# A change to a kernel

A Trainium2 kernel in Tile. Each change is traced through the code before it is run; then its result is given, and at the end why.

## The inputs

From the reference program:

~~~python
D_MODEL = 2048
BATCH = 1
SEQ = 256
DEPTH = 1
CTX_LEN = 256
GRID_W = 64
D_CONV = D_MODEL // 2
CONV_WIDTH = 31
CONV_PAD = (CONV_WIDTH - 1) // 2
D_HGRN = D_MODEL // 2
HGRN_HEAD_DIM = 128
HGRN_HEADS = D_HGRN // HGRN_HEAD_DIM
HGRN_CHUNK = 64
D_FF = 4 * D_MODEL
N_MOD = 6
EPS = 1e-6
D_IN = 5 * D_HGRN + 2 * D_CONV + 2 * D_MODEL
kernel_name = 'hybrid_conformer_hgrn2_diffusion_block'
_drawn_inputs = setup_inputs
def setup_inputs(seed: int = 0) -> dict:
    key = jax.random.key(seed)
    ks = jax.random.split(key, 24)
    f32 = jnp.float32
    def nrm(k, shape, scale):
        return jax.random.normal(k, shape, f32) * scale
    def gain(k, shape):
        return 1.0 + 0.05 * jax.random.normal(k, shape, f32)
    return {
        'x': nrm(ks[0], (BATCH, SEQ, D_MODEL), 1.0),
        'c': nrm(ks[1], (BATCH, D_MODEL), 1.0),
        'ctx': nrm(ks[2], (BATCH, CTX_LEN, D_MODEL), 1.0),
        'c_ctx': nrm(ks[3], (D_MODEL,), 1.0),
        'w_mod': nrm(ks[4], (DEPTH, D_MODEL, N_MOD * D_MODEL), 0.5 * D_MODEL ** -0.5),
        'b_mod': nrm(ks[5], (DEPTH, N_MOD * D_MODEL), 0.02),
        'norm_pre_mix': gain(ks[6], (DEPTH, D_MODEL)),
        'norm_post_mix': gain(ks[7], (DEPTH, D_MODEL)),
        'norm_pre_mlp': gain(ks[8], (DEPTH, D_MODEL)),
        'norm_post_mlp': gain(ks[9], (DEPTH, D_MODEL)),
        'w_in': nrm(ks[10], (DEPTH, D_MODEL, D_IN), D_MODEL ** -0.5),
        'conv_dw_w': nrm(ks[11], (DEPTH, CONV_WIDTH, D_CONV), CONV_WIDTH ** -0.5),
        'conv_dw_b': nrm(ks[12], (DEPTH, D_CONV), 0.02),
        'conv_ln_g': gain(ks[13], (DEPTH, D_CONV)),
        'conv_ln_b': nrm(ks[14], (DEPTH, D_CONV), 0.02),
        'conv_pw_w': nrm(ks[15], (DEPTH, D_CONV, D_MODEL), D_CONV ** -0.5),
        'hgrn_lb_logits': nrm(ks[16], (2, DEPTH + 1, D_HGRN), 0.5),
        'hgrn_norm_g': gain(ks[17], (DEPTH, D_HGRN)),
        'hgrn_out_w': nrm(ks[18], (DEPTH, D_HGRN, D_MODEL), D_HGRN ** -0.5),
        'w_out': nrm(ks[19], (DEPTH, D_MODEL, D_MODEL), D_MODEL ** -0.5),
        'mlp_w1': nrm(ks[20], (DEPTH, D_MODEL, D_FF), D_MODEL ** -0.5),
        'mlp_w2': nrm(ks[21], (DEPTH, D_FF, D_MODEL), D_FF ** -0.5),
    }
def setup_inputs(seed=0):
    import zlib
    import numpy as np
    out = dict(_drawn_inputs(seed))
    spreads = {}
    factors = {'ctx': 5.557,
     'c_ctx': 6.981,
     'norm_pre_mix': 3.022,
     'norm_post_mix': 3.584,
     'norm_pre_mlp': 3.554,
     'norm_post_mlp': 3.82,
     'conv_dw_b': 20.792,
     'conv_ln_g': 23.655,
     'conv_ln_b': 61.48,
     'hgrn_lb_logits': 6.371,
     'hgrn_norm_g': 5.442}
    for name, (base, spread) in spreads.items():
        noise = np.random.default_rng([zlib.crc32(name.encode()), seed]).standard_normal(out[name].shape)
        drawn = base * np.exp(spread * noise) if base else spread * noise
        out[name] = __import__('jax').numpy.asarray(drawn.astype(out[name].dtype))
    for name, factor in factors.items():
        out[name] = (out[name] * factor).astype(out[name].dtype)
    return out
~~~

## The kernel

This version passes the check below. Parts that the changes do not touch are left out, as marked.

~~~python
import collections
from contextlib import ExitStack
import numpy as np
import concourse.bass as bass
import concourse.tile as tile
from concourse import mybir
F32 = mybir.dt.float32
F32R = mybir.dt.float32r
I32 = mybir.dt.int32
U8 = mybir.dt.uint8
AF = mybir.ActivationFunctionType
ALU = mybir.AluOpType
P = 128
T = 256
D = 2048
KT = D // P
DH = 1024
NH = 8
CW = 31
PAD = 15
GW = 64
ROWS = T // GW
EPS = 1e-6
TW = 1024
PAGE = 1024
NPAGE = 30
AHEAD = 4
LAST = 3
FIRST = 3
END = 6
WARM = 28
PB = 4
LIVE = 3
RAWS = 5
KP = 12
WHOLE = 2
FETCH = 13
_PACK = [("c", 16), ("cc", 16), ("bmod", 96), ("g_pm", 16), ("g_pl", 16),
         ("dww", 8 * CW), ("dwb", 8), ("lng", 8), ("lnb", 8), ("lbl", 32), ("hng", 8), ("ident", 128)]
_OFF = {}
# ... lines 41 to 44 left out
NPACK = _o
LEVELS = (1, 2, 4, 8, 16, 32)
class Stream:
    def __init__(self, kn):
        self.kn = kn
        self.items = []
        self.done = 0
        self.behind = []
        self.ready = collections.deque()
        self.raws = collections.deque()
        self.dma = None
    def add(self, ap, paged=False):
        self.items.append((ap, None, paged))
    def add_whole(self, ap, paged=False):
        self.items.append((ap, "whole", paged))
    def add_gemv(self, ap, fn):
        self.items.append((ap, fn, False))
    def fetch(self):
        ap, fn, paged = self.items[self.done + len(self.raws)]
        kn = self.kn
        if fn == "whole" and paged:
            raw = kn.page(F32, "rawpage")[:, :TW]
        else:
            raw = kn.wp.tile([P, TW], F32, name="raw", tag="raw", bufs=RAWS)
        with ExitStack() as after:
            if kn.queued is not None and self.dma is not None:
                after.enter_context(kn.tc.issue_after(self.dma.ins))
            self.dma = kn.nc.sync.dma_start(raw, ap)
        self.raws.append(raw)
    def fetch_to(self, n):
        while len(self.raws) < n:
            out = [fn == "whole" and paged for _, fn, paged in self.items[self.done:self.done + len(self.raws) + 1]]
            if out.count(False) > RAWS or out.count(True) > FETCH - RAWS:
                return
            self.fetch()
    def whole(self):
        self.fetch_to(1)
        self.done += 1
        return self.raws.popleft()
    def prepare(self, behind=()):
# ... lines 85 to 87 left out
        raw = self.raws.popleft()
# ... lines 89 to 96 left out
        else:
            hi = kn.wp.tile([P, TW], F32R, name="whi", tag="whi", bufs=AHEAD)
            lo = kn.wp.tile([P, TW], F32R, name="wlo", tag="wlo", bufs=AHEAD)
# ... lines 100 to 108 left out
    def next(self, ahead=AHEAD):
        while len(self.ready) < ahead and self.done < len(self.items):
            self.prepare()
        while ahead > 1 and self.done < len(self.items) and self.items[self.done][1] is not None:
            self.prepare()
        return self.ready.popleft()
class Kernel:
    def __init__(self, ctx, tc, a, out):
# ... lines 117 to 120 left out
        self.wp = ctx.enter_context(tc.tile_pool(name="wp", bufs=1))
        self.pg = ctx.enter_context(tc.tile_pool(name="pg", bufs=1))
        self.sp = ctx.enter_context(tc.tile_pool(name="sp", bufs=1))
        self.cp = ctx.enter_context(tc.tile_pool(name="cp", bufs=1))
        self.dr = ctx.enter_context(tc.tile_pool(name="dr", bufs=1, space=bass.MemoryType.DRAM))
        self.ps = ctx.enter_context(tc.tile_pool(name="ps", bufs=1, space=bass.MemoryType.PSUM))
# ... lines 127 to 131 left out
    def push(self, gen):
        self.bg.append(gen)
        return gen
    def pump(self, us):
        self.credit = max(self.credit, min(self.credit + us, 2.5))
        for gen in list(self.bg)[:LIVE]:
            while self.credit > 0:
                try:
                    with self.tc.issue_after(self.los[-2].ins):
                        cost = next(gen)
                except StopIteration:
                    self.bg.remove(gen)
                    break
                if cost is None:
                    break
                self.credit -= cost
    def finish(self, gen):
        while gen in self.bg:
            self.credit = 100.0
            self.pump(0.0)
        self.credit = 0.0
    def pe(self, fn, *args, **kw):
        with ExitStack() as after:
            if self.queued:
                after.enter_context(self.tc.issue_after(self.queued[-1]))
            ins = fn(*args, **kw)
        if self.queued is not None:
            self.queued.append(ins.ins)
        return ins
    def page(self, dt, name):
        return self.pg.tile([P, PAGE], dt, name=name, tag="page", bufs=NPAGE)
    def bank(self):
        return self.ps.tile([P, 512], F32, name="bank", tag="bank", bufs=8)
    def small(self, n, name):
        if n <= T:
            return self.sp.tile([P, T], F32, name=name, tag="t1", bufs=7)[:, :n]
        if n <= 512:
            return self.sp.tile([P, 512], F32, name=name, tag="t2", bufs=5)[:, :n]
        return self.page(F32, name)[:, :n]
    def at(self, pages, b, n=1):
        return pages[b // PB][:, (b % PB) * T:(b % PB + n) * T]
    def pages(self, n, dt, name):
        return [self.page(dt, f"{name}{j}") for j in range(n)]
    def parts(self, n, name):
        pages = [self.page(F32R, f"{name}{j}") for j in range(n // 2)]
        return [pages[b // 2][:, (b % 2) * 512:(b % 2 + 1) * 512] for b in range(n)]
    def operand(self, parts):
        return lambda k: (parts[k][:, :T], parts[k][:, T:], parts[k])
    def split_parts(self, src, parts, b, n):
        for j in range(n):
            self.split(src[:, j * T:(j + 1) * T], parts[b + j][:, :T], parts[b + j][:, T:])
    def total(self, acc, out):
        t = self.small(T, "terms")
        self.nc.scalar.copy(out=t, in_=acc[:, T:])
        self.nc.vector.tensor_tensor(out, acc[:, :T], t, op=ALU.add)
    def totals(self, accs, out):
        for j, acc in enumerate(accs):
            self.total(acc, out[:, j * T:(j + 1) * T])
        return out
    def split(self, src, hi, lo):
        return self.nc.scalar.activation(out=hi, in_=src, func=AF.Copy), self.nc.vector.tensor_tensor(lo, src, hi.bitcast(F32), op=ALU.subtract)
    def mm3(self, out, w, x, first, last):
        mm = self.nc.tensor.matmul
        self.pe(mm, out, w[0], x[0], start=first, stop=False)
        self.pe(mm, out, w[0], x[1], start=False, stop=False)
        self.pe(mm, out, w[1], x[0], start=False, stop=last)
    def mm2(self, bank, w, x, ks, nk):
        nc = self.nc
        cut = lambda i: slice(i * P, (i + 1) * P)
        for i, k in enumerate(ks):
            nc.tensor.matmul(bank, w[0][:, cut(i)], x(k)[2], start=(k == 0), stop=False)
        for i, k in enumerate(ks):
            nc.tensor.matmul(bank[:, T:], w[1][:, cut(i)], x(k)[0], start=False, stop=(k == nk - 1))
    def mm3r(self, out, x, w, first, last):
        mm = self.nc.tensor.matmul
        self.pe(mm, out, x[0], w[0], start=first, stop=False)
        self.pe(mm, out, x[0], w[1], start=False, stop=False)
        self.pe(mm, out, x[1], w[0], start=False, stop=last)
    def blocks(self, n, x, nk, evac, us, group=2, first=0):
        for b0 in range(first, first + n, group):
            accs = []
            for j in range(group):
                accs.append(self.bank())
                for h in range(nk // 8):
                    hi, lo = self.stream.next()
                    self.mm2(accs[j], (hi, lo), x, range(8 * h, 8 * h + 8), nk)
                    if h < nk // 8 - 1 or j < group - 1:
                        self.pump(us)
            evac(b0, accs)
            self.pump(us)
    def tokens(self, x, evac, us, end=False, nk=KT, groups=2, pairs=False, pre=None, halves=False, begin=None, turnwise=False, keep=False):
        order = [(tb, j) for j in range(2) for tb in range(2)] if pairs else [(tb, j) for tb in range(2) for j in range(2)]
        def banks(g):
            accs = [self.bank() for _ in range(4)]
            def part(w, k, tb, j):
                xh, xl = x(k)[:2]
                t, c = slice(tb * P, (tb + 1) * P), slice(j * 512, (j + 1) * 512)
                self.mm3r(accs[2 * tb + j], (xh[:, t], xl[:, t]), (w[0][:, c], w[1][:, c]), k == 0, k == (nk - END if end and g == groups - 1 and halves and (tb, j) == order[-1] else nk) - 1)
            return accs, part
# ... lines 231 to 290 left out
    def cut(self, pages, tb, c):
        return pages[2 * tb + c // 2][:, (c % 2) * 512:(c % 2 + 1) * 512]
    def squares(self, out, src):
        junk = self.small(src.shape[-1], "junk")
        self.nc.scalar.activation(out=junk, in_=src, func=AF.Square, accum_out=out)
    def squares2(self, out, src):
        junk = self.small(512, "junk")
        h = src.shape[-1] // 2
        self.nc.scalar.activation(out=junk[:, :h], in_=src[:, :h], func=AF.Square, accum_out=out[:, 0:1])
        s = src[:, h:]
        self.nc.vector.scalar_tensor_tensor(junk[:, h:], s, 1.0, s, op0=ALU.mult, op1=ALU.mult, accum_out=out[:, 1:2])
    def rstd_tok(self, parts):
        r = self.cp.tile([P, 1], F32, name="rtok", tag="rtok", bufs=4)
        self.summed = self.nc.vector.tensor_reduce(r, parts, axis=mybir.AxisListType.X, op=ALU.add)
        return r, *self.rstd(r, r, 1.0 / D)
    def rstd(self, ms, out, scale):
        nc = self.nc
        sqrt = nc.scalar.activation(out=out, in_=ms, func=AF.Sqrt, scale=scale, bias=self.eps)
        return sqrt, nc.vector.reciprocal(out=out, in_=out)
    def run(self):
        nc, a = self.nc, self.a
        pack = self.cp.tile([P, NPACK], F32, name="pack")
# ... lines 313 to 315 left out
        self.ones = self.cp.tile([P, P], F32, name="ones")
        nc.vector.memset(self.ones, 1.0)
        self.ones_r = self.cp.tile([P, P], F32R, name="ones_r")
        nc.scalar.copy(out=self.ones_r, in_=self.ones)
        self.grow, self.grow_gen = {}, {}
        self.mean = self.cp.tile([P, P], F32, name="mean")
        nc.vector.memset(self.mean, 1.0 / DH)
        self.eps = self.cp.tile([P, 1], F32, name="eps")
        nc.vector.memset(self.eps, EPS)
        self.vp = []
        self.modv = self.cp.tile([P, 2 * KT], F32, name="modv")
        self.dot = self.cp.tile([P, 64], F32, name="dot")
# ... lines 328 to 331 left out
        sc = self.cp.tile([P, 32], F32, name="silu_c")
# ... lines 333 to 337 left out
        self.lb = self.cp.tile([P, 16], F32, name="lb")
        self.lbm = self.cp.tile([P, 16], F32, name="lbm")
        mx = self.cp.tile([P, 16], F32, name="lb_mx")
        e2 = self.cp.tile([P, 32], F32, name="lb_e")
# ... lines 342 to 376 left out
        def gemv(n):
            for _ in range(n):
                if gq:
                    st.add_gemv(*gq.popleft())
        def w_in(b):
            for h in range(2):
                st.add(a["wi1"][2 * b + h])
# ... lines 384 to 408 left out
        def w1(q):
            for b in range(32):
                st.add(a["w1"][q * 32 + b], paged=q == 0 and 0 < b < FIRST)
                if b % 6 == 5:
                    gemv(1)
        def w2(q):
            for b in range(32):
                st.add(a["w2"][q * 32 + (b // 8 % 2 * 2 + b // 16) * 8 + b % 8], paged=q == 3 and 32 - END <= b < 32 - LAST)
                if b % 6 == 5:
                    gemv(1)
# ... lines 419 to 426 left out
        r4 = self.cp.tile([P, 4], F32, name="r4")
        first = self.cp.tile([P, 1], F32, name="first")
        ssq0 = self.cp.tile([P, 8], F32, name="ssq0")
# ... lines 430 to 438 left out
                self.pe(nc.tensor.transpose, out=ps[:, n * P:(n + 1) * P], in_=sc[:, i * KT + k:i * KT + k + 1].broadcast_to([P, P]), identity=v["ident"])
            nc.scalar.copy(out=srow[:, i * 512:(i + 1) * 512], in_=ps)
        st.fetch_to(FETCH)
        def block(k):
            return xT[k // 2][:, k % 2 * 512:(k % 2 + 1) * 512]
        def turn_inputs():
            junk = [self.page(F32, "junk")[:, :TW] for i in range(2)]
            square = [None, None]
            for h in range(2):
                for i in range(2):
# ... lines 449 to 454 left out
                    for k in range(8 * h, 8 * h + 8, 2):
                        ps = self.bank()
                        for j in range(2):
                            o = (k + j) % 8 * P
                            for tb in range(2):
                                self.pe(nc.tensor.transpose, out=ps[:, j * T + tb * P:j * T + (tb + 1) * P], in_=xt[i][2 * tb + h][:, o:o + P], identity=v["ident"])
                        o = xT[k // 2].rearrange("p (j i t) -> p i j t", j=2, i=2)[:, 1 - i]
                        pv = ps.rearrange("p (j t) -> p j t", j=2)
# ... lines 463 to 465 left out
                        else:
                            with self.tc.issue_after(square[1].ins):
                                self.last = nc.scalar.copy(out=o, in_=pv)
            nc.vector.tensor_reduce(r4, ssq0.rearrange("p (t n) -> p t n", n=2), axis=mybir.AxisListType.X, op=ALU.add)
            self.rstd(r4, r4, 1.0 / D)
            self.warm(16)
            ps = self.bank()
            for i in range(2):
                for tb in range(2):
                    o = (1 - i) * T + tb * P
                    self.pe(nc.tensor.transpose, out=ps[:, o:o + P], in_=r4[:, 2 * i + tb:2 * i + tb + 1].broadcast_to([P, P]), identity=v["ident"])
            nc.vector.tensor_copy(rrow, ps)
        def normed(k, *behind):
            x = block(k)
            with ExitStack() as after:
                for ins in behind:
                    after.enter_context(self.tc.issue_after(ins.ins))
                self.last3 = nc.vector.tensor_tensor(x, x, rrow, op=ALU.mult)
        def hx(i):
            return self.operand(hparts[i])
        A = self.cp.tile([P, 2 * KT], F32, name="A")
        Av = A.rearrange("p (i k) -> p i k", i=2)
        B = self.cp.tile([P, 2 * KT], F32, name="B")
# ... lines 489 to 491 left out
        def both(k):
            pg = hp[k].rearrange("p (i s t) -> p s i t", i=2, s=2)
            return pg[:, 0], pg[:, 1]
        fq = collections.deque()
        bias1 = self.cp.tile([P, KT], F32, name="bias1")
# ... lines 497 to 510 left out
        def gates(accs):
            e = self.page(F32, "fg")
            for d, acc in enumerate(accs):
                o = e[:, 2 * d * T:2 * (d + 1) * T]
                if d:
                    o = bass.AP(o.tensor, o.offset + T, [o.ap[0], [-T, 2], [1, T]])
                    acc = acc.rearrange("p (i t) -> p i t", i=2)
                nc.scalar.activation(out=o, in_=acc, func=AF.Sigmoid)
            return e
        forget = forget()
        def modulate(k, ps, part):
            row = self.small(T, "row")
            with ExitStack() as after:
                for ins in self.last2[:1] if k else ():
                    after.enter_context(self.tc.issue_after(ins.ins))
                self.last = nc.scalar.copy(out=row, in_=ps)
            yield
            pt = self.bank()
            for j in range(2):
                self.pe(nc.tensor.transpose, out=pt[:, j * P:(j + 1) * P], in_=row[:, j * P:(j + 1) * P], identity=v["ident"])
            cols = self.small(4, "cols")
            with ExitStack() as after:
                if part is not None:
                    after.enter_context(self.tc.issue_after(self.last5.ins))
                nc.vector.tensor_reduce(cols.rearrange("p (j i) -> p j i", i=2), pt[:, :T].rearrange("p (j g f) -> p j f g", j=2, g=4)[:, :, 0:2, :],
                                        axis=mybir.AxisListType.X, op=ALU.add)
            a_, b_ = cols[:, 0:2], cols[:, 2:4]
# ... lines 538 to 559 left out
        def sums(k, *behind):
            if k < WHOLE:
                return None
            part = self.cp.tile([P, 4], F32, name="part", tag="part", bufs=2)
            st.fetch_to(FETCH)
            w = st.whole()
            for n in range(2):
                s = w[:, n * 512:(n + 1) * 512]
                for i in range(2):
                    o = s if i else self.small(512, "junk")
                    with ExitStack() as after:
                        for ins in behind:
# ... lines 572 to 575 left out
        def parts(q, *behind, lo=()):
            st.behind = [behind]
            st.prepare(lo)
            q.append(st.ready.popleft())
# ... lines 580 to 625 left out
        for _ in values:
            pass
        for _ in forget:
            pass
        self.queued = None
        masks = self.cp.tile([P, 6 * 64], U8, name="masks")
        mi = self.page(I32, "masks_in")[:, :6 * 64]
        with self.tc.issue_after(st.dma.ins):
            nc.sync.dma_start(mi, a["masks"])
        self.load_row(0)
        nc.vector.tensor_copy(masks, mi)
        self.masks = masks.rearrange("p (l t) -> p l t", l=6)
        hlat = hx(0)
        for _ in self.values(1, hx, st.next, vb):
            pass
        self.qp = self.pages(2, F32, "q")
        def ev_q(b, accs):
            acc = self.totals(accs, self.small(512, "sum"))
            sg = self.small(512, "sg")
            nc.scalar.activation(out=sg, in_=acc, func=AF.Sigmoid)
            nc.vector.scalar_tensor_tensor(self.at(self.qp, b, 2), acc, P ** -0.5, sg, op0=ALU.mult, op1=ALU.mult)
        self.blocks(8, hlat, KT, ev_q, 1.2)
        self.on = []
        self.osq = self.cp.tile([P, 2 * NH], F32, name="osq")
        self.ended = 0
        heads = []
        for h in range(NH):
            accs = []
            for d in range(2 * (h > 0)):
                accs.append(self.bank())
                for hf in range(2):
                    hi, lo = st.next()
                    for k8 in range(8):
                        k = 8 * hf + k8
                        s = slice(k8 * P, (k8 + 1) * P)
                        self.mm3(accs[d], (hi[:, s], lo[:, s]), both(k), k == 0, k == KT - 1)
                        if k8 == 3 or k8 == 7 and (d, hf) != (1, 1):
                            self.pump(1.95)
            e = gates(accs) if h else self.fg0
            heads.append(self.push(self.head(h, e, self.vp[h // 4])))
            if h > 2:
                self.finish(heads[h - 3])
            self.pump(1.95)
        cgp = self.pages(2, F32, "cg")
        def ev_cg(b, accs):
            acc = self.totals(accs, self.at(cgp, b, 2))
            nc.scalar.activation(out=acc, in_=acc, func=AF.Sigmoid)
        self.blocks(8, hlat, KT, ev_cg, 1.1)
        uh = self.pages(2, F32, "uh")
        uv = self.page(F32, "uv")
        RW = GW + 2 * PAD
        uhv = []
        for u in uh:
            nc.gpsimd.memset(u[:, :2 * ROWS * RW], 0.0)
            uhv += [u[:, j * ROWS * RW:(j + 1) * ROWS * RW].rearrange("p (r w) -> p r w", r=ROWS) for j in range(2)]
        uvv = uv[:, :4 * T].rearrange("p (b t) -> p b t", b=4)
        def ev_cv(b, accs):
            acc = self.totals(accs, self.small(512, "sum"))
            sg = self.at(cgp, b, 2)
            if b < 4:
                for j in range(2):
                    nc.vector.tensor_tensor(uhv[b + j][:, :, PAD:PAD + GW], acc[:, j * T:(j + 1) * T].rearrange("p (r w) -> p r w", r=ROWS),
                                            sg[:, j * T:(j + 1) * T].rearrange("p (r w) -> p r w", r=ROWS), op=ALU.mult)
            else:
                nc.vector.tensor_tensor(uvv[:, b - 4:b - 2, :], acc.rearrange("p (b t) -> p b t", b=2), sg.rearrange("p (b t) -> p b t", b=2), op=ALU.mult)
        self.blocks(8, hlat, KT, ev_cv, 1.1)
        self.rp, self.cv = hparts[1][:NH], hparts[1][NH:]
        conv = self.push(self.conv(uhv, uvv))
        self.sg = self.pages(2, F32, "silu_g")
        def ev_g(tb, c, acc):
            s = self.sg[tb][:, c * 512:(c + 1) * 512]
            nc.scalar.activation(out=s, in_=acc, func=AF.Sigmoid)
            nc.vector.tensor_tensor(s, acc, s, op=ALU.mult)
        self.tokens(hlat, ev_g, 1.3, groups=1)
        for j in range(2):
            heads.append(self.push(self.readout(j)))
        gp = [[None] * 4, [None] * 4]
        def ev_gate(i):
            def ev(tb, c, acc):
                if c % 2 == 0:
                    gp[i][2 * tb + c // 2] = self.page(F32, "gate")
                nc.scalar.activation(out=self.cut(gp[i], tb, c), in_=acc, func=AF.Sigmoid)
            return ev
        self.tokens(hlat, ev_gate(0), 1.3)
        self.tokens(hlat, ev_gate(1), 1.3)
        for g in heads:
            self.finish(g)
        def ev_ho(tb, c, acc):
            y = self.cut(gp[1], tb, c)
            nc.vector.tensor_tensor(y, acc, y, op=ALU.mult)
        self.tokens(self.operand(self.rp), ev_ho, 1.3, nk=8)
        self.finish(conv)
        zh, zl = self.pages(4, F32R, "zh"), self.pages(4, F32R, "zl")
        def ev_pw(tb, c, acc):
            z, y = self.cut(gp[0], tb, c), self.cut(gp[1], tb, c)
            nc.vector.tensor_tensor(z, acc, z, op=ALU.mult)
            nc.vector.tensor_tensor(z, z, y, op=ALU.add)
        def turn_z():
            for k in range(0, KT, 2):
                ps = self.bank()
                for j in range(2):
                    o = (k + j) % 8 * P
                    for tb in range(2):
                        nc.tensor.transpose(out=ps[:, j * T + tb * P:j * T + (tb + 1) * P], in_=gp[0][2 * tb + k // 8][:, o:o + P], identity=v["ident"])
                self.split(ps, self.at(zh, k, 2), self.at(zl, k, 2))
                yield
        zturn = turn_z()
        def pre_pw(g, k):
            for _ in range(2 * (g == 1 and k > 2)):
                next(zturn)
        def pre_wo(g, k):
            if g == 0 and 2 < k < 7:
                next(zturn)
            if g == 0 and 7 < k < 12:
                j = k - 8
                with self.tc.issue_after(self.los[-1].ins):
                    nc.gpsimd.dma_start(xr[j][:, :TW], a["x"][(j // 2) * P:(j // 2 + 1) * P, (j % 2) * TW:(j % 2 + 1) * TW])
        self.tokens(self.operand(self.cv), ev_pw, 1.3, nk=8, pairs=True, pre=pre_pw)
        xr = self.pages(4, F32, "xr")
        yp = self.pages(4, F32, "y")
        mv = self.modv.rearrange("p (i k) -> p i k", k=KT)
        ssq = self.cp.tile([P, 9], F32, name="ssq")
        def gain_row(i, c):
            self.finish(self.grow_gen[i, c // 2])
            return self.grow[i, c // 2][:, (c % 2) * 512:(c % 2 + 1) * 512]
        ssq2 = self.cp.tile([P, 4], F32, name="ssq2")
        sx, sxy, syy = (self.cp.tile([P, n], F32, name=f"s{n}{m}") for m, n in enumerate((4, 4, 5)))
        A2 = self.cp.tile([P, KT], F32, name="A2")
        def gained(tb, c, acc):
            nc.vector.tensor_tensor(self.cut(yp, tb, c), acc, gain_row(0, c), op=ALU.mult)
        less, more = (self.cp.tile([P, 1], F32, name=f"sxx{n}") for n in range(2))
        def square(out, src):
            nc.vector.scalar_tensor_tensor(self.small(src.shape[-1], "junk"), src, 1.0, src, op0=ALU.mult, op1=ALU.mult, accum_out=out)
        def ev_wo(tb, c, acc):
            x, y, q = self.cut(xr, tb, c), self.cut(yp, tb, c), ssq[:, 4 * tb + c:4 * tb + c + 1]
# ... lines 761 to 795 left out
        def dot(x, y, c):
            return nc.vector.scalar_tensor_tensor(self.small(512, "junk"), y, 2.0, x, op0=ALU.mult, op1=ALU.mult, accum_out=sxy[:, c:c + 1])
        def scale(tb, i, r, s=slice(0, 512)):
            return nc.vector.tensor_scalar(out=self.cut(yp, tb, i)[:, s], in0=self.cut(xr, tb, i)[:, s], scalar1=r, scalar2=None, op0=ALU.mult)
        def total(parts):
            out = self.cp.tile([P, 1], F32, name="total", tag="total", bufs=4)
            return out, nc.vector.tensor_reduce(out, parts, axis=mybir.AxisListType.X, op=ALU.add)
        def ev_last(x, y, q, acc):
# ... lines 804 to 814 left out
            t, u = (self.cp.tile([P, 1], F32, name=f"u{n}") for n in range(2))
# ... lines 816 to 818 left out
            r2 = self.cp.tile([P, 1], F32, name="r2")
            nc.scalar.activation(out=r2, in_=u, func=AF.Sqrt, scale=1.0 / D, bias=more)
            nc.vector.reciprocal(out=r2, in_=r2)
            d2, d12 = (self.small(P, f"diag{n}") for n in range(2))
            made = [nc.scalar.activation(out=d2, in_=v["ident"], func=AF.Copy, scale=r2),
                    nc.vector.tensor_scalar(out=d12, in0=v["ident"], scalar1=r, scalar2=r2, op0=ALU.mult, op1=ALU.mult)]
            self.diags = d2, d12
            def add(i, s, scaled=True):
                x1 = self.cut(xr, 1, i)[:, s]
                nc.vector.scalar_tensor_tensor(x1, self.cut(yp, 1, i)[:, s], r, x1, op0=ALU.mult, op1=ALU.add)
                return scaled and scale(1, i, r2, s)
# ... lines 830 to 841 left out
        def up(q):
            def ev(tb, c, acc):
                if c % 2 == 0:
                    self.hidden[tb] = self.page(F32, "turned")
                r = self.small(512, "relu")
                nc.scalar.activation(out=r, in_=acc, func=AF.Relu)
                sq = self.small(512, "rsq")
                nc.scalar.activation(out=sq, in_=r, func=AF.Square)
                self.turn_blocks(self.hidden[tb], c % 2, sq)
                if (tb, c % 2) == (1, 1):
                    turns.setdefault(q, []).append(self.push(self.turn_hidden(hid, q, list(self.hidden))))
            self.hidden = [None, None]
            self.tokens(h2x, ev, 1.4, groups=2 if q else 1, keep=True)
            self.finish(turns[q][0])
        def gained2(yp, tb, c, s=slice(0, 512)):
            nc.vector.tensor_tensor(self.cut(yp, tb, c)[:, s], self.cut(y2, tb, c)[:, s], gain_row(1, c)[:, s], op=ALU.mult)
        def down(q):
            uh_, ul_ = hid[q]
            def pre(g, k):
                if (g, k) == (1, 6):
                    self.finish(turns[q][1])
            def ev(tb, c, acc):
                y = self.cut(y2, tb, c)
                if q == 0:
                    nc.scalar.copy(out=y, in_=acc)
                    return
                end = (tb, c) == (1, 3) and q == 3
# ... lines 869 to 894 left out
                            nc.tensor.matmul(ps, v["ident"], x1[:, s], start=True, stop=False)
# ... lines 896 to 912 left out
    def first_up(self, y, x, A, B, h2):
        nc, st = self.nc, self.stream
        ident = self.v["ident"]
# ... lines 916 to 918 left out
        def load(k, *behind, lo=()):
            st.behind = [behind] if behind else []
            st.prepare(lo)
            ws[k] = st.ready.popleft()
        def put(o, k, tb):
            return self.pe(nc.tensor.transpose, out=o, in_=y[2 * tb + k // 8][:, k % 8 * P:(k % 8 + 1) * P], identity=ident)
        def high(k, tb, ps):
            a, b = cols(k)
            return nc.scalar.activation(out=h2[k][:, toks[tb]], in_=ps, func=AF.Identity, scale=a, bias=b)
        def low(k, tb, t):
            return nc.vector.tensor_tensor(h2[k][:, T:][:, toks[tb]], t, h2[k][:, toks[tb]].bitcast(F32), op=ALU.subtract)
        def full(ps, k):
            a, b = cols(k)
            t = self.small(ps.shape[-1], "turned")
            return t, nc.scalar.activation(out=t, in_=ps, func=AF.Identity, scale=a, bias=b)
        def mm(k, tb, j, term):
            x_, w_ = ((0, 0), (0, 1), (1, 0))[term]
            self.pe(nc.tensor.matmul, accs[tb][j], h2[k][:, x_ * T:(x_ + 1) * T][:, toks[tb]], ws[k][w_][:, j * 512:(j + 1) * 512],
                    start=(k == 0 and term == 0), stop=(k == KT - 1 and term == 2))
        def row(k, tb, terms=(0, 1, 2)):
            for j in range(2):
                for term in terms:
                    mm(k, tb, j, term)
# ... lines 942 to 1033 left out
        for tb in range(2):
            for j in range(2):
                r = self.small(512, "relu")
                nc.scalar.activation(out=r, in_=accs[tb][j], func=AF.Relu)
                sq = self.small(512, "rsq")
                nc.scalar.activation(out=sq, in_=r, func=AF.Square)
                self.turn_blocks(self.hidden[tb], j, sq)
    def split_at(self, src, parts, t):
        return self.split(src, parts[:, t], parts[:, T:][:, t])
    def turn_blocks(self, page, j, src):
        out = page[:, :TW].rearrange("p (j b r) -> p b j r", j=4, b=8)[:, 4 * j:4 * j + 4]
        self.nc.vector.transpose(out=out, in_=src.rearrange("p (b j r) -> p b j r", b=4, j=4))
    def turn_hidden(self, hid, q, pages):
        nc = self.nc
        parts = hid.setdefault(q, ([], []))
        back = []
        for tb in range(2):
            back.append(self.swapped(pages[tb]))
        for _ in range(10):
            yield None
# ... lines 1054 to 1056 left out
        for tb in range(2):
            for n in range(2):
                src = back[tb].rearrange("p (i b r) -> p b i r", i=4, b=8)[:, PB * n:PB * n + PB]
                hi, lo = (pages[n][:, :TW].rearrange("p (b t i r) -> p b t i r", b=PB, t=2, i=4)[:, :, tb] for pages in new)
                with self.tc.issue_after(self.his[-1].ins):
                    self.split(src, hi, lo)
            yield 1.4
    def warm(self, n=WARM):
        ps = self.bank()
        for _ in range(n):
            self.pe(self.nc.tensor.matmul, ps[:, :P], self.ones_r, self.ones_r, start=True, stop=True)
    def swapped(self, page):
        nc = self.nc
        there = self.dr.tile([P, TW], F32, name="there", tag="there", bufs=4)
        nc.gpsimd.dma_start(there, page[:, :TW])
        back = self.page(F32, "back")[:, :TW]
        for j in range(4):
            nc.gpsimd.dma_start(back[32 * j:32 * j + 32].rearrange("c (i f) -> c i f", i=4),
                                there[:, j * T:(j + 1) * T].rearrange("(i c) f -> c i f", i=4))
        return back
    def gemv(self, raw, i, k, h):
        nc = self.nc
# ... lines 1079 to 1090 left out
    def dots(self, raw, j, b):
        nc = self.nc
        if b == 0:
            self.srow = self.silu_row()
        if (j, b) == (0, 20):
            self.load_row(1)
        nc.vector.scalar_tensor_tensor(raw, raw, 1.0, self.srow, op0=ALU.mult, op1=ALU.mult, accum_out=self.dot[:, 32 * j + b:32 * j + b + 1])
        if (j, b) == (1, 31):
            o = 3 * KT
            nc.vector.tensor_tensor(self.dot[:, 0:32], self.dot[:, 0:32], self.dot[:, 32:64], op=ALU.add)
            nc.vector.tensor_tensor(self.modv, self.dot[:, 0:32], self.v["bmod"][:, o:o + 32], op=ALU.add)
    def load_row(self, j):
        self.crow = self.page(F32, "silu_row")[:, :TW]
        with self.tc.issue_after(self.stream.dma.ins):
            self.nc.sync.dma_start(self.crow, self.a["crow"][j:j + 1, :].partition_broadcast(P))
    def silu_row(self):
        nc = self.nc
        row = self.crow
        for i in range(2):
            s = row[:, i * 512:(i + 1) * 512]
            t = self.small(512, "sig")
            nc.scalar.activation(out=t, in_=s, func=AF.Sigmoid)
            nc.vector.tensor_tensor(s, s, t, op=ALU.mult)
        return row
    def gain_row(self, acc, i, h):
        nc = self.nc
        g, b = self.page(F32, "gain")[:, :TW], self.page(F32, "bias")[0:1, :TW]
        nc.gpsimd.dma_start(b, self.a["bgain"][2 * i + h:2 * i + h + 1, :])
        nc.gpsimd.dma_start(g, self.a["gain"][2 * i + h:2 * i + h + 1, :].partition_broadcast(P))
        yield None
        while not self.room:
            yield None
        nc.vector.tensor_tensor(acc[0:1, :], acc[0:1, :], b, op=ALU.add)
        parts = []
        for j in range(2):
            parts.append([self.sp.tile([P, 512], F32R, name="gpart", tag="t2", bufs=5) for i in range(2)])
            self.split(acc[:, j * 512:(j + 1) * 512], *parts[j])
            yield 1.2
        for _ in range(3 if i else 4):
# ... lines 1130 to 1132 left out
        for j in range(2):
            ps = banks[j]
            for n, w in enumerate(parts[j]):
                nc.tensor.matmul(ps, self.ones_r, w, start=(n == 0), stop=(n == 1))
            s = slice(j * 512, (j + 1) * 512)
            nc.vector.tensor_tensor(row[:, s], ps, g[:, s], op=ALU.mult)
            yield 0.6
    def values(self, ch, hx, tiles, begun=None):
        nc = self.nc
        accs = [self.bank() for _ in range(4)]
        for kq in range(begun is not None, 8):
# ... lines 1144 to 1149 left out
                def small_terms(o, t, xl):
                    self.pe(nc.tensor.matmul, o, xl[:, t], hi[:, s], start=False, stop=last)
# ... lines 1152 to 1160 left out
            if kq == 7:
                self.vp.append(begun or self.pages(2, F32, f"v{ch}"))
                for i in range(2):
                    for tb in range(2):
                        v, acc = self.vp[ch][i][:, tb * 512:(tb + 1) * 512], accs[2 * i + tb]
                        if begun:
                            nc.vector.tensor_tensor(v, acc, v, op=ALU.add)
                        else:
                            nc.scalar.copy(out=v, in_=acc)
            yield
    def values_begun(self, hx, w):
        nc = self.nc
        pages = self.pages(2, F32, "v1")
        for i in range(2):
            accs = [self.bank() for _ in range(2)]
            for k in range(2):
                s = slice(k * 512, (k + 1) * 512)
                xh, xl = hx(i)(k)[:2]
                for tb in range(2):
                    t, o = slice(tb * P, (tb + 1) * P), accs[tb]
                    self.pe(nc.tensor.matmul, o, xh[:, t], w[0][:, s], start=(k == 0), stop=False)
                    self.pe(nc.tensor.matmul, o, xh[:, t], w[1][:, s], start=False, stop=False)
                    self.pe(nc.tensor.matmul, o, xl[:, t], w[0][:, s], start=False, stop=(k == 1))
            for tb in range(2):
                self.last4 = nc.scalar.copy(out=pages[i][:, tb * 512:(tb + 1) * 512], in_=accs[tb])
        return pages
    def head(self, h, e, vp):
        nc = self.nc
        ev = e[:, :TW].rearrange("p (i t) -> p i t", t=T)
        for d in range(2):
            s = e[:, 2 * d * T:2 * (d + 1) * T]
            nc.vector.tensor_scalar(out=s, in0=s, scalar1=self.lbm[:, 8 * d + h:8 * d + h + 1], scalar2=self.lb[:, 8 * d + h:8 * d + h + 1],
                                    op0=ALU.mult, op1=ALU.add)
        yield 0.7
        x6 = self.sp.tile([P, 6 * T], F32, name="x6", tag="x6", bufs=2)
        nc.scalar.activation(out=x6[:, 0:2 * T], in_=e[:, 0:2 * T], func=AF.Copy, scale=-1.0, bias=1.0)
        nc.scalar.activation(out=x6[:, 4 * T:6 * T], in_=e[:, 2 * T:4 * T], func=AF.Copy, scale=-1.0, bias=1.0)
        q = self.at(self.qp, h)
        nc.vector.tensor_tensor(x6[:, 2 * T:4 * T].rearrange("p (i t) -> p i t", t=T), ev[:, 2:0:-1, :],
                                q.rearrange("p (o t) -> p o t", o=1).broadcast_to([P, 2, T]), op=ALU.mult)
        ks = self.small(T, "ksum")
        nc.vector.tensor_tensor(ks, x6[:, T:2 * T], x6[:, 4 * T:5 * T], op=ALU.add)
        yield 1.0
        sc = self.small(512, "sc")
        sc4 = sc.rearrange("p (c t) -> p c t", c=4)
        near = sc[:, P:2 * P]
        near2 = near.rearrange("p (b t) -> p b t", b=2)
        def halves(o, step, n, m):
            return bass.AP(x6.tensor, x6.offset + o, [x6.ap[0], [2 * m, n // (2 * m)], [step + m, 2], [1, m]])
        def side(name, o, step, m):
            t = self.small(T, name)
            nc.scalar.copy(out=t.rearrange("p (n s m) -> p n s m", s=2, m=m), in_=halves(o, step, T, m))
            return t
        def decay(m):
            lo = x6[:, 0:3 * T].rearrange("p (n w) -> p n w", w=2 * m)[:, :, 0:m]
            hi = x6[:, 3 * T:6 * T].rearrange("p (n w) -> p n w", w=2 * m)[:, :, m:2 * m]
            d = e[:, 0:4 * T].rearrange("p (n w) -> p n w", w=2 * m)
            nb = 3 * T // (2 * m)
            no = T // (2 * m)
            nc.vector.tensor_tensor(lo, lo, d[:, 0:nb, m:m + 1].broadcast_to([P, nb, m]), op=ALU.mult)
            nc.vector.tensor_tensor(hi, hi, d[:, no:no + nb, 0:1].broadcast_to([P, nb, m]), op=ALU.mult)
            if m < 128:
                nc.vector.tensor_tensor(d[:, :, 0:1], d[:, :, 0:1], d[:, :, m:m + 1], op=ALU.mult)
        for levels in ((0, 1, 2), (4, 8, 16), (32, 64, 128)):
            ops = []
# ... lines 1226 to 1241 left out
            ps = self.bank()
            for n, (m, left, right) in enumerate(ops):
                for b in range(2):
                    for g in range(2):
                        o = b * P + g * 64
                        r = b * P + (1 - g) * 64 if m == 64 else o
                        nc.tensor.matmul(ps[64 * g:64 * g + 64, n * P + b * 64:n * P + b * 64 + 64], left[:, o:o + 64],
                                         right[:, r:r + 64] if right is not None else halves(2 * T + o, T, 64, m), start=True, stop=True)
            if levels[-1] == 128:
                far = self.bank()
                for b in range(2):
                    w = x6[:, T:T + P] if b == 0 else x6[:, 4 * T + P:5 * T]
                    r = x6[:, 3 * T + P:4 * T] if b == 0 else x6[:, 2 * T:2 * T + P]
                    nc.tensor.matmul(far[:, b * P:(b + 1) * P], w, r, start=True, stop=True)
            for n, (m, _, _) in enumerate(ops):
                pv = ps[:, n * P:(n + 1) * P].rearrange("p (b t) -> p b t", b=2)
                if m == 0:
                    nc.scalar.copy(out=near, in_=ps[:, n * P:(n + 1) * P])
                elif m == 64:
                    for g in range(2):
                        nc.scalar.copy(out=sc4[64 * g:64 * g + 64, 0::3, 64 - 64 * g:128 - 64 * g], in_=pv[64 * g:64 * g + 64])
                else:
                    i = LEVELS.index(m)
                    nc.vector.copy_predicated(near2, self.masks[:, i:i + 1, :].broadcast_to([P, 2, 64]), pv)
            if levels[-1] == 128:
                for g in range(2):
                    nc.scalar.copy(out=sc4[64 * g:64 * g + 64, 0::3, 64 * g:64 * g + 64], in_=near2[64 * g:64 * g + 64])
                nc.scalar.copy(out=sc4[:, 1:3, :], in_=far[:, :T].rearrange("p (b t) -> p b t", b=2))
            decay(levels[-1])
            yield 1.8
        yield None
        pt = self.bank()
        for j, o in enumerate((0, P, 5 * T, 5 * T + P)):
            nc.tensor.transpose(out=pt[:, j * P:(j + 1) * P], in_=x6[:, o:o + P], identity=self.v["ident"])
        kt = self.small(512, "kt")
        nc.scalar.copy(out=kt, in_=pt)
        yield None
        c = (h % 4) * P
        ps = self.bank()
        for d in range(2):
            for tb in range(2):
                nc.tensor.matmul(ps[:, d * P:(d + 1) * P], kt[:, (2 * d + tb) * P:(2 * d + tb + 1) * P],
                                 vp[1][:, tb * 512 + c:tb * 512 + c + P], start=(tb == 0), stop=(tb == 1))
        st = self.small(T, "state")
        nc.scalar.copy(out=st, in_=ps[:, 0:T])
        yield None
        po = self.bank()
        for tb in range(2):
            o = po[:, tb * P:(tb + 1) * P]
            for d in range(2):
                nc.tensor.matmul(o, x6[:, (3 - d) * T + tb * P:(3 - d) * T + (tb + 1) * P], st[:, d * P:(d + 1) * P], start=(d == 0), stop=False)
            for sb in range(2):
                nc.tensor.matmul(o, sc[:, sb * T + tb * P:sb * T + (tb + 1) * P], vp[0][:, sb * 512 + c:sb * 512 + c + P], start=False, stop=(sb == 1))
        if h % PB == 0:
            self.on.append(self.page(F32, "o"))
        o = self.at(self.on, h)
        nc.scalar.copy(out=o, in_=po[:, :T])
        for tb in range(2):
            junk = self.small(P, "junk")
            nc.scalar.activation(out=junk, in_=o[:, tb * P:(tb + 1) * P], func=AF.Square, accum_out=self.osq[:, 2 * h + tb:2 * h + tb + 1])
        self.ended += 1
    def readout(self, j):
        nc = self.nc
        while self.ended < 4 * (j + 1):
            yield None
        r = self.osq[:, 8 * j:8 * j + 8]
        self.rstd(r, r, 1.0 / P)
        for h in range(4 * j, 4 * j + 4):
# ... lines 1310 to 1316 left out
            for tb in range(2):
                nc.tensor.transpose(out=ps[:, tb * P:(tb + 1) * P], in_=o[:, tb * P:(tb + 1) * P], identity=self.v["ident"])
            g = self.v["hng"][:, h:h + 1]
            hi, lo = self.rp[h][:, :T], self.rp[h][:, T:]
# ... lines 1321 to 1323 left out
    def conv(self, uhv, uvv):
# ... lines 1325 to 1339 left out
        for b in range(4, 8):
            o, u = out(b), uvv[:, b - 4, :].rearrange("p (r w) -> p r w", r=ROWS)
            nc.vector.tensor_scalar(out=o, in0=u, scalar1=dww[:, b, PAD:PAD + 1], scalar2=v["dwb"][:, b:b + 1], op0=ALU.mult, op1=ALU.add)
            for dr in (-3, -2, -1, 1, 2, 3):
                r0, r1 = max(0, -dr), min(ROWS, ROWS - dr)
                nc.vector.scalar_tensor_tensor(o[:, r0:r1], u[:, r0 + dr:r1 + dr], dww[:, b, PAD + dr:PAD + dr + 1], o[:, r0:r1], op0=ALU.mult, op1=ALU.add)
            yield 1.6
        bc = lambda r: r.rearrange("p (o t) -> p o t", o=1).broadcast_to([P, PB, T])
        kt_ = lambda pg: pg[:, :TW].rearrange("p (b t) -> p b t", b=PB)
        def sums(src):
            red = self.small(512, "lnred")
            for j in range(2):
                nc.vector.tensor_reduce(red[:, j * T:(j + 1) * T], kt_(src[j]).rearrange("p b t -> p t b"), axis=mybir.AxisListType.X, op=ALU.add)
            return red
        def mean(red):
            m = self.bank()
            for j in range(2):
                nc.tensor.matmul(m[:, :T], self.mean, red[:, j * T:(j + 1) * T], start=(j == 0), stop=(j == 1))
            return m
# ... lines 1359 to 1363 left out
        yield None
        mu = self.small(T, "lnmu")
        nc.scalar.copy(out=mu, in_=m[:, :T])
        for j in range(2):
            nc.vector.tensor_tensor(kt_(y[j]), kt_(y[j]), bc(mu), op=ALU.subtract)
# ... lines 1369 to 1393 left out
_IN = [("pack", (P, NPACK), F32), ("x", (T, D), F32), ("ctx", (T, D), F32), ("bgain", (4, TW), F32), ("gain", (4, TW), F32), ("masks", (P, 6 * 64), I32),
       ("wms", (WHOLE * KT // 4, P, TW), F32), ("wm0", ((KT - WHOLE) * KP // 4, P, TW), F32), ("wmd", (KT - WHOLE, P, TW), F32), ("crow", (2, TW), F32), ("wmt", (64, P, TW), F32), ("wm1", (64, P, TW), F32), ("wi0", (16, P, TW), F32), ("wf0", (4, P, TW), F32), ("wi1", (80, P, TW), F32),
       ("wi2", (80, P, TW), F32),        ("wpw", (16, P, TW), F32), ("who", (16, P, TW), F32), ("wo", (32, P, TW), F32), ("w1", (128, P, TW), F32), ("w2", (128, P, TW), F32)]
def _masks():
    s, t = np.arange(P)[:, None] % 64, np.arange(64)[None, :]
    out = []
    for m in LEVELS:
        out.append((s // (2 * m) == t // (2 * m)) & (s // m != t // m))
    return np.concatenate([o.astype(np.int32) for o in out], axis=1)
def kernel(x, c, ctx, c_ctx, w_mod, b_mod, norm_pre_mix, norm_post_mix, norm_pre_mlp, norm_post_mlp,
# ... lines 1404 to 1409 left out
    def cb(w):
        w = f(w)
        kt, n = w.shape[0] // P, w.shape[1] // P
        return w.reshape(kt // 8, 8, P, n, P).transpose(3, 0, 2, 1, 4).reshape(-1, P, TW)
    def rows(w):
        n = w.shape[0] // P
        return w.reshape(n, P, 2, TW).transpose(2, 0, 1, 3).reshape(-1, P, TW)
    def row(w):
        w = f(w)
        return w.reshape(8, 2, P, w.shape[1] // 512, 512).transpose(3, 0, 2, 1, 4).reshape(-1, P, TW)
    def by_block(w):
        n = w.shape[0] // P
        return w.reshape(n // 4, 4, P, 2, KT, P)[:, :, :, ::-1].transpose(4, 0, 2, 1, 3, 5).reshape(-1, P, TW)
    parts = {
# ... lines 1424 to 1426 left out
        "dwb": cols(conv_dw_b), "lng": cols(conv_ln_g), "lnb": cols(conv_ln_b), "lbl": cols(hgrn_lb_logits), "hng": cols(hgrn_norm_g),
        "ident": np.eye(P, dtype=np.float32),
    }
    wm, wi, w1, w2 = f(w_mod)[0], f(w_in)[0], f(mlp_w1)[0], f(mlp_w2)[0]
# ... lines 1431 to 1455 left out
    a = {n: nc.dram_tensor(n, s, dt, kind="ExternalInput").ap() for n, s, dt in _IN}
    out = nc.dram_tensor("out", (T, D), F32, kind="ExternalOutput").ap()
# ... lines 1458 to 1463 left out
~~~

## The check

Each version is built for the chip and then run in the instruction-level simulator with its race detector on. The run must end, and the outputs must be finite and agree with the reference within bounds. A version can fail by a data race, a semaphore race, a deadlock, NaN or inf, wrong values, a read of memory that it has not written, or a refusal by the build. The simulator fills memory that was never written with NaN and refuses most reads of bytes that still belong to an earlier tile. Tile gives a tile its slot at its first write; tiles of one tag take their slots in the order in which the code first writes them, while other ready work may be reordered; a deadlock over slots is found when the kernel is built.

## Change 1, to the kernel above

~~~diff
--- before.py
+++ after.py
@@ -661,10 +661,10 @@
                         self.mm3(accs[d], (hi[:, s], lo[:, s]), both(k), k == 0, k == KT - 1)
                         if k8 == 3 or k8 == 7 and (d, hf) != (1, 1):
                             self.pump(1.95)
+            if h > 2:
+                self.finish(heads[h - 3])
             e = gates(accs) if h else self.fg0
             heads.append(self.push(self.head(h, e, self.vp[h // 4])))
-            if h > 2:
-                self.finish(heads[h - 3])
             self.pump(1.95)
         cgp = self.pages(2, F32, "cg")
         def ev_cg(b, accs):
@@ -1192,6 +1192,8 @@
             nc.vector.tensor_scalar(out=s, in0=s, scalar1=self.lbm[:, 8 * d + h:8 * d + h + 1], scalar2=self.lb[:, 8 * d + h:8 * d + h + 1],
                                     op0=ALU.mult, op1=ALU.add)
         yield 0.7
+        while self.ended < h - 1:
+            yield None
         x6 = self.sp.tile([P, 6 * T], F32, name="x6", tag="x6", bufs=2)
         nc.scalar.activation(out=x6[:, 0:2 * T], in_=e[:, 0:2 * T], func=AF.Copy, scale=-1.0, bias=1.0)
         nc.scalar.activation(out=x6[:, 4 * T:6 * T], in_=e[:, 2 * T:4 * T], func=AF.Copy, scale=-1.0, bias=1.0)
@@ -1269,12 +1271,20 @@
                 nc.scalar.copy(out=sc4[:, 1:3, :], in_=far[:, :T].rearrange("p (b t) -> p b t", b=2))
             decay(levels[-1])
             yield 1.8
-        yield None
-        pt = self.bank()
-        for j, o in enumerate((0, P, 5 * T, 5 * T + P)):
-            nc.tensor.transpose(out=pt[:, j * P:(j + 1) * P], in_=x6[:, o:o + P], identity=self.v["ident"])
+        flip, back = e[:, 0:512], e[:, 512:1024]
+        for d, o in enumerate((0, 5 * T)):
+            nc.vector.transpose(out=flip.rearrange("p (j b r) -> p b j r", j=4, b=4)[:, 2 * d:2 * d + 2],
+                                in_=x6[:, o:o + T].rearrange("p (b j r) -> p b j r", b=2, j=4))
+        there = self.dr.tile([P, 512], F32, name="kthere", tag="kthere", bufs=2)
+        nc.gpsimd.dma_start(there, flip)
+        for j in range(4):
+            nc.gpsimd.dma_start(back[32 * j:32 * j + 32].rearrange("c (i f) -> c i f", i=4),
+                                there[:, j * P:(j + 1) * P].rearrange("(i c) f -> c i f", i=4))
+        yield 0.9
+        for _ in range(3):
+            yield None
         kt = self.small(512, "kt")
-        nc.scalar.copy(out=kt, in_=pt)
+        nc.scalar.copy(out=kt.rearrange("p (b i r) -> p b i r", i=4, b=4), in_=back.rearrange("p (i b r) -> p b i r", i=4, b=4))
         yield None
         c = (h % 4) * P
         ps = self.bank()
~~~

### Trace

1. The diff, hunk by hunk.
 - Head loop: `self.finish(heads[h - 3])` moves ahead of `gates(accs)` and `push`. It touches the order in which "page" slots are asked for.
 - `head`, top: `while self.ended < h - 1: yield None` before `x6` (tag "x6", bufs=2).
 - `head`, after the level loop: four PE transposes through bank `pt` give way to two `nc.vector.transpose` into `flip = e[:, 0:512]`, a DRAM tile `kthere` [128, 512] with bufs=2, one store and four loads on gpsimd into `back = e[:, 512:1024]`, costs 0.9 and three `None`.
 - `kt` (tag "t2") is now copied from a permuted view of `back` instead of from PSUM.

2. Can the gate hang the Python generators? Head 0 tests `0 < -1` and head 1 tests `0 < 0`, so both pass. Head 2 needs one ended head, head 7 needs six. `ended` rises at the end of each head. `pump` serves `list(self.bg)[:LIVE]` from the front, so older heads are served first. `finish(heads[0])` at h=3 runs head 0, which has no gate. `finish(heads[4])` at h=7 needs `ended >= 3` for head 4, and heads 0 to 3 were finished at h=3 to 6. A waiting head yields `None`, which breaks to the next generator and does not block it. Every gate opens.

3. Does the gate alter x6 slots badly? Head h first writes x6 only once at least h-1 heads have ended. Ends come in order, so the reads of x6 by head h-2, the last being the `po` matmuls, already stand in the code. With two slots, at most heads h-1 and h hold one. The queue for "x6" cannot wait on an instruction that stands later in the code.

4. Is `e` dead when `flip` overwrites it? The last reader is `decay(levels[-1])` with m=128: nb = 768/256 = 3, no = 1. It reads `d[:, 0:3, 128:129]` and `d[:, 1:4, 0:1]`, and the write to `d` is skipped because `m < 128` is false. After that no line of `head` reads `e` as gates. For h=0, `e` is `self.fg0`, whose making is left out; `head` already rewrites all 1024 columns of it in place, so no printed line needs the old values. Tile orders the overwrite after the reads, since both are accesses of one tile. The Trainium skill warns that a DRAIN does not make a same-engine read-after-write safe, so decay's write to x6 followed by the transpose's read of it needs a wait; that dependency is a tracked tile access and gets one.

5. Shapes of the DVE transposes. `flip` is 512 wide as (j=4, b=4, r=32), viewed p b j r and sliced to `[:, 2d:2d+2]`, giving [128, 2, 4, 32]. The input is `x6[:, o:o+256]` as (b=2, j=4, r=32), also [128, 2, 4, 32]. For d=0, o=0 covers the old offsets 0 and P; for d=1, o=5T covers 5T and 5T+P. Together the two writes cover b=0..3, so all 512 columns are written before the store reads them. Both operands are fp32 in SBUF, and every block is 32x32, which is the DVE form in "VectorE: DVE Perf Modes" of the Trainium skill.

6. Does the full permutation give kt? Take source partition p = 32i+s and column t = 32j+c of block b. The DVE swaps within partition group i: flip[32i+c, j, b, s] = X_b[32i+s, 32j+c]. The store copies flip to `there`. Load j reads columns j*128..j*128+127, i.e. all (b, s) for that j, and row 32i+c goes to back[32j+c, i*128 + b*32 + s]. So back[t, i, b, s] = X_b[p, t].
 First case: i=0, s=0, j=0, b=0 gives back[0, 0] = X_0[0, 0]. Middle: p=70 (i=2, s=6), t=45 (j=1, c=13), b=1 gives flip[77, 128+32+6], there[77, 166], then back[45, 256+32+6 = 294]. The copy maps i=2, b=1, r=6 to kt column 128+64+6 = 198, which is P+70, as the old `pt` had. Last: p=127, t=127, b=3: back[127, 384+96+31 = 511] goes to kt column 511. Both views in the copy have shape [128, 4, 4, 32]. The values are the same as before.

7. Are the DMA patterns legal? `back[32j:32j+32]` keeps partitions in dim 0, with c (i f) split along the free axis. The partition split `(i c) f -> c i f` is on the DRAM side only, where the skill's warning about later dims stepping SBUF partitions does not reach. There is no cast, so nothing is asked of SWDGE beyond a copy. Each run is 128 fp32 = 512 bytes, and the four loads write all 128 partitions of `back`, 4*128 columns each. No byte that `kt` reads is unwritten.

8. Are the DMAs ordered? Two DMAs on one queue, a store and a load of what it wrote, are not ordered by it. Store to load goes through the tile `there`, and loads to `scalar.copy` through `e`; both are tracked and wait on completion. `flip` and `back` are disjoint halves, so a load landing while the store reads cannot touch the store's bytes. The loads also follow decay's reads of columns 512..1023 by the tracked write-after-read.

9. Does the longer life of `e` run the "page" tag out? `e` now lives until the kt copy. Visible pages at gates(7): hparts 16, vp 2, qp 1, o 2, the silu row 1, and e of heads 5, 6, 7 at most, giving 25 of 30. Pages of `gemv` and `gain_row` at that time are in left-out or unscheduled lines, so the sum is not complete. The moved `finish` makes head h-3's release stand before e(h), capping gates pages at three.

10. What of the pages after the loop? An iteration with h>0 pumps eight times at 1.95; in the printed lines a head costs 0.7+1.0+5.4+0.9 = 8.0 plus a few `None` turns, and the left-out lines of the level loop add to both. So heads 5 and 6 can still be unfinished at the end of the loop. Head 7 gets that last pump and the 16 pumps of 1.1 in `ev_cg`'s blocks: about seven for the printed cost and six for the None turns, so it may end only after cg. If it lags, at the `uh` memsets the count is 16+2+2(o)+2(cg)+2+1+1(e7) = 26, qp having been read by then. The remaining head work asks for no new page, so it can free e7 while a memset waits. The gpsimd queue order is set by what is ready, so a page-starved memset need not precede head 7's DMA.

11. "t2" and banks. Two heads in flight hold two `sc` and up to two `kt`; `gates` and `ev_cg` take none, and `total` takes "t1". A fifth slot remains for the silu row's `sig`. `pt` is gone, so PSUM demand falls by one bank per head. The removed PE reads of x6 leave its state matmuls reading `kt` and `vp`, which are still tracked.

12. `pump` wraps `next(gen)` in `issue_after(self.los[-2].ins)`, where the low parts come from VectorE in `prepare`. That adds edges from the new vector transposes to an instruction already issued in code, which points backwards and cannot close a cycle.

13. Weighing. The riskiest new access is the gpsimd round trip through halves of `e`; it closes on the last `decay` preceding it, on tracked tiles, and on the index map of step 6. What stays open is page pressure from unseen lines, a possible build deadlock, which the moved `finish` counters. The forecast is that the version passes.

Verdict before the run: it passes the check (chance of passing: 85 in 100).

### Result

The version passed the check. It also gave the right result on a Trainium2 chip.

## Why change 1 passed

A near version deadlocked:

~~~text
DeadlockException: Deadlock detected!
Tile x6_3214 (needed by I-3215, InstActivation from kernel.py::1196) is waiting for a slot of tag 'x6' (without tag= or offset=, a tile's tag is its name) of pool 'sp' (bufs=2); all of that tag's slots are held by x6_2655, x6_2920.
Tile whi_3388 (needed by I-3390, InstActivation from kernel.py::104) is waiting for a slot of tag 'whi' (without tag= or offset=, a tile's tag is its name) of pool 'wp' (bufs=4); all of that tag's slots are held by whi_3119, whi_3183, whi_3244, whi_3324.
[cut]
~~~

From that version to this one:

~~~diff
--- before.py
+++ after.py
@@ -662,8 +662,8 @@
                         if k8 == 3 or k8 == 7 and (d, hf) != (1, 1):
                             self.pump(1.95)
+            if h > 2:
+                self.finish(heads[h - 3])
             e = gates(accs) if h else self.fg0
             heads.append(self.push(self.head(h, e, self.vp[h // 4])))
-            if h > 2:
-                self.finish(heads[h - 3])
             self.pump(1.95)
         cgp = self.pages(2, F32, "cg")
@@ -1193,4 +1193,6 @@
                                     op0=ALU.mult, op1=ALU.add)
         yield 0.7
+        while self.ended < h - 1:
+            yield None
         x6 = self.sp.tile([P, 6 * T], F32, name="x6", tag="x6", bufs=2)
         nc.scalar.activation(out=x6[:, 0:2 * T], in_=e[:, 0:2 * T], func=AF.Copy, scale=-1.0, bias=1.0)
@@ -1270,5 +1272,5 @@
             decay(levels[-1])
             yield 1.8
-        flip = self.small(512, "kflip")
+        flip, back = e[:, 0:512], e[:, 512:1024]
         for d, o in enumerate((0, 5 * T)):
             nc.vector.transpose(out=flip.rearrange("p (j b r) -> p b j r", j=4, b=4)[:, 2 * d:2 * d + 2],
@@ -1276,10 +1278,9 @@
         there = self.dr.tile([P, 512], F32, name="kthere", tag="kthere", bufs=2)
         nc.gpsimd.dma_start(there, flip)
-        back = self.small(512, "kback")
         for j in range(4):
             nc.gpsimd.dma_start(back[32 * j:32 * j + 32].rearrange("c (i f) -> c i f", i=4),
                                 there[:, j * P:(j + 1) * P].rearrange("(i c) f -> c i f", i=4))
         yield 0.9
-        for _ in range(5):
+        for _ in range(3):
             yield None
         kt = self.small(512, "kt")
~~~

The easiest place to break was slot supply for heads in flight, above all tag 'x6' with `bufs=2`. A DMA round trip and several `yield None` turns lengthen each head, so a third head can ask for `x6` before an older head's last reads, the `po` matmuls, have been written. `while self.ended < h - 1: yield None` prevents this: head h first writes `x6` only when at least h-1 heads have ended, so only head h-1 can still hold a slot and the old reads stand earlier in the code.

The near version lacked that loop, and its message shows the state: x6_3214 waits while x6_2655 and x6_2920 hold both slots, and whi_3388 waits too. The link between x6 and whi is cut from the message. Likely the older heads' remaining work was pumped behind later weight splits through `issue_after(self.los[-2].ins)`.

The other differences also relieve slots: `flip, back` inside `e` take two tiles per head off tag "t2", three turns replace five, and `finish` now precedes `gates`. No run shown separates their shares. The rule comes from the message and the stated slot order of a tag. The data stays right because the last `decay`, the final reader of `e` as gates, precedes the overwrite.

The trace in hindsight. Step 3 decided it: the gate leaves at most heads h-1 and h with an x6 slot. The last step ranked the DMA round trip as riskiest instead, although the near run broke on slots.

Step 10 is false in "six for the None turns": the three-turn loop, the one after `kt` and the one after `st` make five, and the left-out lines of the level loop add eight.

Step 12 rests on the left-out body of `prepare` for `los`. Its "cannot close a cycle" considered edges without slots. Step 11 left out the four `gpart` tiles of `gain_row`, also tag "t2" with five slots. Step 9's page sum, 25, recounts correctly but rests on left-out users.

The pass settles the page, t2 and edge doubts for this build; the chip result supports the transposition of step 6.

To carry over. When a change lengthens interleaved generators that hold a tile of a small tag, check that each new first write stands in the code after the last reads of the tile whose slot it needs, and count every tag the added tiles use.
